# A change to a kernel

A Trainium2 kernel in raw Bass for eight cores. Each change is traced through the code before it is run; then its result is given, and at the end why.

## The inputs

From the reference program:

~~~python
D_MODEL = 1024
BATCH = 1
SEQ = 1024
DEPTH = 1
N_HEADS_A = 16
N_KV_A = 2
HEAD_DIM_A = 64
GROUP_A = N_HEADS_A // N_KV_A
CMP_BLOCK = 32
CMP_STRIDE = 16
CMP_HIDDEN = 128
SEL_BLOCK = 64
SEL_TOPK = 16
WINDOW = 512
Q_BLOCK = 128
N_HEADS_R = 4
KEY_DIM_R = 128
VAL_DIM_R = 256
RET_CHUNK = 128
D_FF = ((8 * D_MODEL + 767) // 768) * 256
ROPE_THETA = 10000.0
EPS = 1e-6
NEG = -1e30
BIG = 1e9
W_Q_A = N_HEADS_A * HEAD_DIM_A
W_KV_A = 3 * 2 * N_KV_A * HEAD_DIM_A
W_G_A = 3 * N_HEADS_A
W_Q_R = N_HEADS_R * KEY_DIM_R
W_K_R = N_HEADS_R * KEY_DIM_R
W_V_R = N_HEADS_R * VAL_DIM_R
W_G_R = N_HEADS_R * VAL_DIM_R
W_MERGE = 2 * D_MODEL
IN_WIDTHS = (W_Q_A, W_KV_A, W_G_A, W_Q_R, W_K_R, W_V_R, W_G_R, W_MERGE)
IN_SPLITS = tuple(int(v) for v in np.cumsum(IN_WIDTHS)[:-1])
N_IN = sum(IN_WIDTHS)
kernel_name = "nsa_retention_gated_hybrid_block"
_drawn_inputs = setup_inputs
def setup_inputs(seed: int = 0) -> dict:
    key = jax.random.key(seed)
    ks = jax.random.split(key, 20)
    f32 = jnp.float32
    L = DEPTH
    nrm = lambda k, shape, s: jax.random.normal(k, shape, f32) * s
    gain = lambda k: 1.0 + 0.1 * jax.random.normal(k, (L, D_MODEL), f32)
    cmp_in = CMP_BLOCK * HEAD_DIM_A
    return {
        "x": jax.random.normal(ks[0], (BATCH, SEQ, D_MODEL), f32),
        "g_pre_mix": gain(ks[1]),
        "w_in": nrm(ks[2], (L, D_MODEL, N_IN), D_MODEL ** -0.5),
        "cmp_pos_k": nrm(ks[3], (L, CMP_BLOCK, HEAD_DIM_A), 0.1),
        "cmp_w1_k": nrm(ks[4], (L, cmp_in, CMP_HIDDEN), cmp_in ** -0.5),
        "cmp_w2_k": nrm(ks[5], (L, CMP_HIDDEN, HEAD_DIM_A), CMP_HIDDEN ** -0.5),
        "cmp_pos_v": nrm(ks[6], (L, CMP_BLOCK, HEAD_DIM_A), 0.1),
        "cmp_w1_v": nrm(ks[7], (L, cmp_in, CMP_HIDDEN), cmp_in ** -0.5),
        "cmp_w2_v": nrm(ks[8], (L, CMP_HIDDEN, HEAD_DIM_A), CMP_HIDDEN ** -0.5),
        "w_branch_a": nrm(ks[9], (L, N_HEADS_A * HEAD_DIM_A, D_MODEL), (N_HEADS_A * HEAD_DIM_A) ** -0.5),
        "w_branch_b": nrm(ks[10], (L, N_HEADS_R * VAL_DIM_R, D_MODEL), (N_HEADS_R * VAL_DIM_R) ** -0.5),
        "w_out": nrm(ks[11], (L, D_MODEL, D_MODEL), D_MODEL ** -0.5),
        "g_post_mix": gain(ks[12]),
        "g_pre_ffn": gain(ks[13]),
        "w_ffn_gate": nrm(ks[14], (L, D_MODEL, D_FF), D_MODEL ** -0.5),
        "w_ffn_up": nrm(ks[15], (L, D_MODEL, D_FF), D_MODEL ** -0.5),
        "w_ffn_down": nrm(ks[16], (L, D_FF, D_MODEL), D_FF ** -0.5),
        "g_post_ffn": gain(ks[17]),
    }
def setup_inputs(seed=0):
    import zlib
    import numpy as np
    out = dict(_drawn_inputs(seed))
    spreads = {}
    factors = {'cmp_pos_k': 8.0}
    for name, (base, spread) in spreads.items():
        noise = np.random.default_rng([zlib.crc32(name.encode()), seed]).standard_normal(out[name].shape)
        drawn = base * np.exp(spread * noise) if base else spread * noise
        out[name] = __import__('jax').numpy.asarray(drawn.astype(out[name].dtype))
    for name, factor in factors.items():
        out[name] = (out[name] * factor).astype(out[name].dtype)
    return out
~~~

## The kernel

This version passes the check below. Parts that the changes do not touch are left out, as marked.

~~~python
from contextlib import ExitStack
import concourse.bass as bass
from concourse import mybir
F32 = mybir.dt.float32
FR = mybir.dt.float32r
ALU = mybir.AluOpType
ACT = mybir.ActivationFunctionType
AX = mybir.AxisListType
P = 128
CORES = 8
S = 1024
D = 1024
KC = D // P
CH = S // P
# ... lines 15 to 18 left out
DH = 64
# ... lines 20 to 26 left out
FCH = FF // 256
# ... lines 28 to 30 left out
BLOCK = 2048
B_KV, B_KR, B_KW, B_QA, B_GATE, B_QR, B_VR, B_FILL = 0, 2, 4, 5, 9, 10, 12, 16
FILLERS = ("gate",) * 2 + ("merge",) * 4 + ("b",) * 2
N_FILL, FIRST_B = len(FILLERS), FILLERS.index("b")
B_WA = B_FILL + 2 * N_FILL
B_WO, B_FFN = B_WA + 4, B_WA + 8
# ... lines 37 to 39 left out
NB = B_FFN + 3 * FCH
B_W1 = NB
ATT_SPLITS = range(B_FILL + 4, B_WA + 3)
POOL_SPLITS = [B_QA + 2, B_FILL + 1, B_FILL + 2, B_FILL + 3, *ATT_SPLITS, B_FFN + 2, *DOWN[:-3]]
WHOLE = (B_WO, B_WO + 1)
BLOCK_WIDTH = {b: KC * 48 if b == B_GATE else BLOCK for b in range(NB)}
DVE_HI = list(ATT_SPLITS)[1::2]
JOIN = {B_WO: 6, B_WO + 1: 7, B_WO + 2: 8}
SLOT, _round = list(range(6)), [0, 1, 2, 3]
for _b in range(6, NB):
    SLOT.append(JOIN[_b] if _b in JOIN else _round.pop(0))
    _round.append(SLOT[-1])
SLOT_USE = [SLOT[:b + 1].count(SLOT[b]) for b in range(NB)]
# ... lines 53 to 56 left out
C_ID = 48
C_MASK = C_ID + P
N_MASK = 2 * P + DH
C_W2K, C_W2V = C_MASK + N_MASK, C_MASK + N_MASK + P
# ... lines 61 to 63 left out
N_CONST = C_DEC + RH * P
def layer(nc, xt_d, x_d, w_d, const_d, rope_d, pad_d, gain_d, out_d):
    with ExitStack() as ctx:
        def sem(name):
            return ctx.enter_context(nc.semaphore(name))
        def tile(scope, name, shape, dt=F32):
            return scope.enter_context(nc.sbuf_tensor(name, [P, *shape], dt))
# ... lines 71 to 77 left out
        const = tile(ctx, "const_table", [N_CONST])
# ... lines 79 to 84 left out
        ps = ctx.enter_context(nc.psum_tensor("ps", [P, 8, HALF], F32))
        ident = const[:, C_ID:C_ID + P]
# ... lines 87 to 116 left out
        w1 = [tile(sc2a, f"cmp_w1_{c}", [BLOCK]) for c in "kv"]
# ... lines 118 to 121 left out
        kk = tile(sc2, "sel_k_hi_twice", [KV, S], FR)
        kkw = tile(sc2, "win_cmp_k_hi_twice", [KV, NWIN * P + DH], FR)
        klo = tile(sc2, "sel_k_lo_pad", [KV, S], FR)
        klw = tile(sc2, "win_cmp_k_lo_pad", [KV, NWIN * P + DH], FR)
        kch, kcl = kkw[:, :, NWIN * P:], klw[:, :, NWIN * P:]
        maskr = tile(sc2, "masks_r", [N_MASK], FR)
        identr = tile(sc2, "ident_r", [P], FR)
        gates = tile(sc2, "gates", [3 * HEADS])
        sc2b = ExitStack()
        kcs = tile(sc2b, "cmp_in_k", [KV, 16 * CPITCH])
        vcs = tile(sc2b, "cmp_in_v", [KV, 16 * CPITCH])
        qrow = tile(sc2b, "q_rows", [D])
        qt = tile(sc2b, "q_rope_part", [HALF])
        qrr = tile(sc2b, "ret_q_rows", [RH * P])
        GH = tile(sc2b, "ret_state_pre_hi", [KC, P], FR)
        GL = tile(sc2b, "ret_state_pre_lo", [KC, P], FR)
        vo = tile(sc2b, "ret_v_own", [2, DV])
        Rf = tile(sc2b, "ret_state", [2, DV])
        im = tile(sc2b, "ret_inner", [RH * P])
        qdT = tile(sc2b, "ret_q_T", [RH * P])
        kT = tile(sc2b, "ret_k_T", [RH * P])
        hb = tile(sc2b, "cmp_bias", [2])
        hid = tile(sc2b, "cmp_hidden", [2, KV * NCMP])
# ... lines 145 to 158 stand in the diff
        sco = ExitStack()
        vS = tile(sco, "sel_v_hi_lo", [CH, KV, P], FR)
        vW = tile(sco, "win_v_hi_lo", [NWIN, KV, P], FR)
        vC = tile(sco, "cmp_v_hi_lo", [KV, P], FR)
        sco.close()
        scb.close()
        scg = ExitStack()
        glog = tile(scg, "ret_gate", [D])
        scg.close()
        sc4 = ExitStack()
        turned = [(tile(sc4, f"rows_T_hi{i}", [KC, P], FR), tile(sc4, f"rows_T_lo{i}", [KC, P], FR)) for i in range(2)]
        slots += weight_slots(sc4, "late", 1)
        gain = tile(sc4, "gain_rows", [3, D])
        mixT = tile(sc4, "mix_T", [4, P])
        tile(sc4, "left_free", [256])
        tile(sc4, "gates_and_branches_in_place", [4 * D])
        slots += weight_slots(sc4, "last", 2)
        sc4a = ExitStack()
# ... lines 177 to 192 left out
        w1_loaded = [sem("cmp_w1_k_loaded"), sem("cmp_w1_v_loaded")]
        block_hi, block_hi_dve = sem("block_hi"), sem("block_hi_dve")
        block_lo, block_lo_pool = sem("block_lo"), sem("block_lo_pool")
        multiplied = sem("blocks_multiplied")
# ... lines 197 to 207 left out
        def n_mult(b):
            return b - 4
        def load_sp(sp, b):
            before = earlier(b)
            if before is not None and before < 5:
                sp.wait_ge(*((kv_done, CH) if before < B_KR else (kr_done, CH)))
            elif before is not None:
                sp.wait_ge(multiplied, n_mult(before))
            if b == B_WO:
                sp.wait_ge(multiplied, n_mult(B_FILL + 2 * FIRST_B - 1))
            elif b in JOIN:
                sp.wait_ge(att_s, 2 * HEADS)
            sp.dma_start(raw_of(b), w_d[b, :, 0:BLOCK_WIDTH[b]]).then_inc(raw_loaded[SLOT[b]], 16)
        def split_act(act, b):
            act.wait_ge(raw_loaded[SLOT[b]], 16 * SLOT_USE[b])
            nc.scalar.activation(split_of(b)[0], raw_of(b), ACT.Copy).then_inc(block_hi, 1)
        def half_split_act(act, b, half):
# ... lines 225 to 227 left out
            done = nc.scalar.activation(split_of(b)[0][:, at], raw_of(b)[:, at], ACT.Copy)
# ... lines 229 to 233 left out
        def wait_hi(engine, b):
            if b in DVE_HI:
                engine.wait_ge(block_hi_dve, DVE_HI.index(b) + 1)
            else:
                engine.wait_ge(block_hi, sum(e not in DVE_HI and e not in WHOLE for e in range(b + 1)))
# ... lines 239 to 255 left out
        def split_dve(dve, b):
            wait_hi(dve, b)
            hi, lo = split_of(b)
            nc.vector.tensor_tensor(lo, raw_of(b), hi.bitcast(F32), ALU.subtract).then_inc(block_lo, 1)
# ... lines 260 to 263 left out
        def project_pe(pe, out, xh, xl, b, n, per, k0=0, k1=KC, wait=True, count=True):
            for k in range(k0, k1):
# ... lines 266 to 273 left out
                if count and r == per - 1:
                    mm.then_inc(multiplied, 1)
# ... lines 276 to 325 left out
        def x_hi_act(act, c, first=False):
# ... lines 327 to 332 left out
            nc.scalar.activation(x_of(c)[0][:, k], xt[:, c % 2, k], ACT.Copy).then_inc(x_hi, 1)
# ... lines 334 to 341 left out
        def keys_hi_act(act, c):
# ... lines 343 to 345 left out
            nc.scalar.activation(kph[:, c % 2, :], key_rows(c), ACT.Copy).then_inc(kp_hi, 1)
        def rows_hi_act(act, c):
            if c >= 1:
                act.wait_ge(g_done, KC * c)
            nc.scalar.activation(xsh[:], xr[:, c % 2, :], ACT.Copy).then_inc(xs_hi, 1)
        def stage1_act(act):
# ... lines 352 to 355 left out
            nc.scalar.activation(split_of(0)[0][:, 0:BLOCK // 2], raw_of(0)[:, 0:BLOCK // 2], ACT.Copy).then_inc(first_hi, 1)
            x_hi_act(act, 0)
            act.wait_ge(raw_loaded[0], 16)
            nc.scalar.activation(split_of(0)[0][:, BLOCK // 2:], raw_of(0)[:, BLOCK // 2:], ACT.Copy).then_inc(block_hi, 1)
            for b in (1, 2, 3):
                split_act(act, b)
# ... lines 362 to 364 left out
            for c in range(CH):
# ... lines 366 to 370 left out
                for dst, at in ((vs, 2 * P), (vcr, 3 * P), (rows, 0)):
                    w = 2 * P if dst is rows else P
                    done = nc.scalar.activation(dst[:, c, :], ps[:, c % 2, at:at + w], ACT.Copy, scale=rstd[:, c:c + 1])
# ... lines 374 to 382 left out
                for h in range(RH):
                    at = slice(h * P, (h + 1) * P)
                    nc.scalar.activation(key_rows(c)[:, at], ps[:, 3 + c % 2, at], ACT.Copy,
                                         scale=kscale[:, c, h:h + 1]).then_inc(kr_out, 1)
                if c >= WIN0:
                    act.wait_ge(kw_done, c - WIN0 + 1)
                    nc.scalar.activation(wrows[:, :, c - WIN0, :], ps[:, 2, 0:2 * P].rearrange("p (a n) -> p a n", a=2), ACT.Copy,
# ... lines 390 to 396 left out
                if c in (1, 3):
                    split_act(act, B_KW if c == 1 else B_QA)
# ... lines 399 to 407 left out
        def x_scale_dve(dve, c):
# ... lines 409 to 412 left out
            decay = const[:, C_DK + RH * c:C_DK + RH * (c + 1)]
# ... lines 414 to 419 left out
        def state_dve(dve, c):
            for f in range(KC):
                i = KC * c + f
                dve.wait_ge(g_done, i + 1)
                g = const[:, C_GT + f:C_GT + f + 1]
# ... lines 425 to 436 left out
        def stage1_dve(dve):
# ... lines 438 to 446 left out
            for b in (1, 2, 3):
                split_dve(dve, b)
# ... lines 449 to 451 left out
            for c in range(CH):
# ... lines 453 to 466 left out
                if c in (1, 3):
                    split_dve(dve, B_KW if c == 1 else B_QA)
# ... lines 469 to 485 left out
        def x_gain_pool(pool, c, first=False):
# ... lines 487 to 491 left out
            g = const[:, C_GT + k.start:C_GT + k.stop].unsqueeze(2).to_broadcast([P, k.stop - k.start, P])
# ... lines 493 to 513 left out
        def stage1_sp(sp):
            def x_turned(c, k, loaded):
                sp.dma_start(xt[:, c % 2, k], xt_d[c, :, k.start * P:k.stop * P].rearrange("p (k n) -> p k n", n=P)).then_inc(loaded, 16)
            def x_rows(c):
                sp.dma_start(xr[:, c % 2, :], x_d[c * P:(c + 1) * P, :]).then_inc(xr_loaded[c % 2], 16)
            sp.dma_start(const[:, 0:C_ID], const_d[:, 0:C_ID]).then_inc(gains_loaded, 16)
            x_turned(0, x_part(0, True), x_first_loaded)
            sp.dma_start(raw_of(0)[:, 0:BLOCK // 2], w_d[0, :, 0:BLOCK // 2]).then_inc(first_loaded, 16)
            x_turned(0, x_part(0, False), xt_loaded[0])
            sp.dma_start(raw_of(0)[:, BLOCK // 2:], w_d[0, :, BLOCK // 2:]).then_inc(raw_loaded[0], 16)
            for b in (1, 2, 3):
                load_sp(sp, b)
            x_turned(1, x_part(1, False), xt_loaded[1])
            x_rows(0)
            sp.dma_start(rope[:], rope_d).then_inc(rope_loaded, 16)
            x_rows(1)
            sp.dma_start(const[:, C_ID:], const_d[:, C_ID:]).then_inc(consts_loaded, 16)
            for c in range(2, CH):
                sp.wait_ge(x_lo, x_n(c - 2))
                x_turned(c, x_part(c, False), xt_loaded[c % 2])
                sp.wait_ge(xs_lo, c - 1)
                x_rows(c)
                if c == 2:
                    load_sp(sp, 4)
                    load_sp(sp, 5)
        qa_out, gate_out, qr_out = sem("q_out"), sem("gate_out"), sem("ret_q_out")
        q_roped, qr_roped = sem("q_roped"), sem("ret_q_roped")
        t_done, t_act, t_dve = sem("turned"), sem("turned_act"), sem("turned_dve")
        pads_set, c2_set = sem("pads_set"), sem("stage2_consts_set")
# ... lines 543 to 555 left out
        def turn_pe(pe, i, sources):
# ... lines 557 to 561 left out
            for j, src in enumerate(sources):
                mm = nc.tensor.transpose(ps[:, t_bank(i), j * P:(j + 1) * P], src, ident)
# ... lines 564 to 566 left out
        def values_pe(pe, h):
# ... lines 568 to 574 left out
            project_pe(pe, ps[:, vr_bank(h), 0:DV], XH, XL, B_VR + h, DV, 8, count=False)
        def state_values_pe(pe, h):
            pe.wait_ge(gs_lo, h + 1)
            project_pe(pe, ps[:, vr_bank(h), DV:2 * DV], GH, GL, B_VR + h, DV, 8, wait=False)
        def hidden_of(t):
            return ps[:, t, 0:KV * (NCMP + 2)].rearrange("p (v n) -> p v n", v=KV)
        def mlp_pe(pe, t):
            pe.wait_ge(qa_out, t + 1)
            pe.wait_ge(w1_loaded[t], 16)
# ... lines 584 to 586 left out
            src = (kcs, vcs)[t]
            for j in range(16):
                at = 2 * j % 16 * CPITCH + j // 8
                mm = nc.tensor.matmul(hidden_of(t), w1[t][:, j * P:(j + 1) * P], src[:, :, at:at + NCMP + 2],
# ... lines 591 to 610 left out
        Q_BANKS, CMP_BANK = (2, 0), 1
        def turn_q_pe(pe, g):
            pe.wait_ge(q_roped, g + 1)
            pe.wait_ge(*((gate_out, 1) if g == 0 else (cmp_hid, 1)))
            for j in range(4):
                mm = nc.tensor.transpose(ps[:, Q_BANKS[g], j * P:(j + 1) * P],
                                         qrow[:, (4 * g + j) * P:(4 * g + j + 1) * P], ident)
            mm.then_inc(tq_done, 1)
        def stage2_pe(pe):
# ... lines 620 to 623 left out
            for g in range(2):
                pe.wait_ge(kv_out, OWN + g)
                project_pe(pe, ps[:, g, :], XH, XL, B_QA + 2 * g, HALF, 4)
# ... lines 627 to 656 left out
            nc.tensor.matmul(ps[:, CMP_BANK, 0:KV * NCMP], const[:, C_W2K:C_W2K + P], hid[:, 0, :], start=True, stop=True)
            for v in range(KV):
                mm = nc.tensor.matmul(ps[0:NCMP, CMP_BANK, 256 + v * DH:256 + (v + 1) * DH],
                                      hid[:, 1, v * NCMP:(v + 1) * NCMP], const[:, C_W2V:C_W2V + DH], start=True, stop=True)
# ... lines 661 to 673 left out
        def turned_keys_act(act, i):
            hi, _, at, w = turned_keys(i)
            act.wait_ge(t_done, i + 1)
            for v in range(KV):
                half = slice(64 * v, 64 * v + 64)
                done = nc.scalar.activation(hi[half, v, at], ps[half, t_bank(i), 0:w], ACT.Copy)
# ... lines 680 to 694 left out
        def turned_cmp_act(act, i):
            act.wait_ge(t_done, i + 1)
            nc.scalar.activation(turned_cmp(i)[:, 0], by_offset(i, slice(0, 64)), ACT.Copy).then_inc(t_act, 1)
# ... lines 698 to 700 left out
        def state_split_act(act, h):
            if h >= 1:
                act.wait_ge(multiplied, n_mult(B_VR + h - 1))
            else:
                act.wait_ge(g_added, KC * OWN)
            nc.scalar.activation(GH[:], G[:, :, h * P:(h + 1) * P], ACT.Copy).then_inc(gs_hi, 1)
# ... lines 707 to 709 left out
        def value_out_act(act, h):
            act.wait_ge(multiplied, n_mult(B_VR + h))
            if h >= 2:
                act.wait_ge(o_done, h - 1)
            nc.scalar.activation(vo[:, h % 2, :], ps[:, vr_bank(h), 0:DV], ACT.Copy, scale=rs_own).then_inc(vo_out, 1)
# ... lines 715 to 717 left out
        def hidden_act(act, t):
            act.wait_ge(cmp_mlp, t + 1)
            nc.scalar.activation(hb[:, t:t + 1], hidden_of(t)[:, 0, NCMP + 1:NCMP + 2], ACT.Copy).then_inc(cmp_hb, 1)
# ... lines 721 to 723 left out
        def o_out_act(act, h):
            act.wait_ge(o_done, h + 1)
            nc.scalar.activation(ret[:, h, :], ps[:, O_BANKS[h], 0:DV], ACT.Copy).then_inc(o_out, 1)
        def stage2_act(act):
            for b in range(B_QA + 1, B_GATE + 1):
                split_act(act, b)
# ... lines 730 to 732 left out
            act.wait_ge(multiplied, n_mult(B_QA + 1))
            act.wait_ge(aq_scale, 1)
            nc.scalar.activation(qrow[:, 0:HALF], ps[:, 0, :], ACT.Copy, scale=aqscale[:]).then_inc(qa_out, 1)
            split_act(act, B_QR)
            act.wait_ge(multiplied, n_mult(B_QA + 3))
            nc.scalar.activation(qrow[:, HALF:D], ps[:, 1, :], ACT.Copy, scale=aqscale[:]).then_inc(qa_out, 1)
            split_act(act, B_QR + 1)
# ... lines 740 to 742 left out
            split_act(act, B_VR)
            act.wait_ge(multiplied, n_mult(B_GATE))
            nc.scalar.activation(gates[:], ps[:, 2, 0:48], ACT.Copy, scale=rs_own).then_inc(gate_out, 1)
            state_split_act(act, 0)
            act.wait_ge(multiplied, n_mult(B_QR + 1))
            act.wait_ge(q_scale, 1)
            for h in range(RH):
                at = slice(h * P, (h + 1) * P)
                nc.scalar.activation(qrr[:, at], ps[:, 3, at], ACT.Copy, scale=qscale[:, h:h + 1]).then_inc(qr_out, 1)
            split_act(act, B_VR + 1)
            turned_keys_act(act, T_KW0)
            turned_keys_act(act, T_KW1)
            act.wait_ge(t_done, T_K + 1)
            nc.scalar.activation(kT[:, 0:256], ps[:, t_bank(T_K), 0:256], ACT.Copy).then_inc(t_act, 1)
            value_out_act(act, 0)
            state_split_act(act, 1)
            split_act(act, B_VR + 2)
            value_out_act(act, 1)
            state_split_act(act, 2)
            hidden_act(act, 0)
            act.wait_ge(t_done, T_Q + 1)
            nc.scalar.activation(qdT[:, 0:256], ps[:, t_bank(T_Q), 0:256], ACT.Copy).then_inc(t_act, 1)
            turned_q_act(act, 0)
            split_act(act, B_VR + 3)
# ... lines 767 to 775 stand in the diff
            nc.scalar.activation(kch[:, :, 0:NCMP], ps[:, CMP_BANK, 0:KV * NCMP].rearrange("p (v n) -> p v n", v=KV), ACT.Copy)\
                .then_inc(cmp_out, 1)
            nc.scalar.activation(vC[0:NCMP, :, 0:DH], ps[0:NCMP, CMP_BANK, 256:256 + P].rearrange("p (v n) -> p v n", v=KV),
                                 ACT.Copy).then_inc(cmp_out, 1)
            o_out_act(act, 0)
            o_out_act(act, 1)
            split_act(act, B_FILL + 2)
            value_out_act(act, 3)
            exp_act(act, 0, 0)
            exp_act(act, 0, 1)
            o_out_act(act, 2)
            split_act(act, B_FILL + 3)
            exp_act(act, 1, 0)
            o_out_act(act, 3)
            exp_act(act, 1, 1)
        def turned_q_act(act, g):
            act.wait_ge(tq_done, g + 1)
# ... lines 793 to 802 stand in the diff
                src = ps[64 * a:64 * a + 64, Q_BANKS[g], :].rearrange("p (h n) -> p h n", h=4)
                done = nc.vector.tensor_tensor(q2[64:128, 8 * g + a:8 * g + 8:2, :], src,
                                               q2[0:64, 8 * g + a:8 * g + 8:2, :].bitcast(F32), ALU.subtract)
            done.then_inc(q_lo, 1)
        def stats_dve(dve, h):
            dve.wait_ge(o_out, h + 1)
            nc.vector.bn_stats(bst[:, h, :], ret[:, h, :]).then_inc(bn, 1)
        def stage2_dve(dve):
            split_dve(dve, B_QA + 1)
            split_dve(dve, B_QA + 3)
            split_dve(dve, B_GATE)
            turned_keys_dve(dve, T_KS0)
            turned_cmp_dve(dve, T_KC0)
            turned_cmp_dve(dve, T_VC0)
            for t, x in enumerate((kcs, vcs)):
                pos = const[:, C_POS + 16 * t:C_POS + 16 * (t + 1)].rearrange("p (n r) -> p r n", n=2)
                for v in range(KV):
                    spare = x[0:64, v, :].rearrange("p (r e n) -> p r e n", e=2, n=CPITCH)[:, :, :, NCMP + 1:]
                    for e in range(2):
                        done = nc.vector.tensor_copy(spare[:, :, e, :], pos[64 * e:64 * e + 64])
                done.then_inc(cmp_pos, 1)
            split_dve(dve, B_QR)
            split_dve(dve, B_QR + 1)
# ... lines 826 to 834 stand in the diff
            turned_keys_dve(dve, T_KW1)
            dve.wait_ge(t_act, T_K + 1)
            nc.vector.tensor_copy(kT[:, 256:512], ps[:, t_bank(T_K), 256:512]).then_inc(t_dve, 1)
            state_out_dve(dve, 0)
            state_split_dve(dve, 1)
            split_dve(dve, B_VR + 2)
            for t in (klo, klw):
                nc.vector.memset(t[64:128].bitcast(F32), 0.0).then_inc(pads_set, 1)
            state_out_dve(dve, 1)
            state_split_dve(dve, 2)
            dve.wait_ge(t_act, T_Q + 1)
            nc.vector.tensor_copy(qdT[:, 256:512], ps[:, t_bank(T_Q), 256:512]).then_inc(t_dve, 1)
            turned_q_dve(dve, 0)
# ... lines 848 to 869 stand in the diff
            nc.vector.reciprocal(gates[:], gates[:]).then_inc(g_inv, 1)
            dve.wait_ge(g_inv, 1)
            nc.vector.tensor_scalar(gates[:, 0:48:3], gates[:, 0:48:3], const[:, C_VALID:C_VALID + 1], None, ALU.mult)\
                .then_inc(g_ok, 1)
            dve.wait_ge(g_ok, 1)
            dve.wait_ge(cmp_out, 2)
            dve.wait_ge(pads_set, 3)
            nc.vector.tensor_tensor(kcl[0:64, :, 0:NCMP], ps[0:64, CMP_BANK, 0:KV * NCMP].rearrange("p (v n) -> p v n", v=KV),
# ... lines 878 to 884 stand in the diff
            weights_dve(dve, 0, 0)
            weights_dve(dve, 0, 1)
            max_dve(dve, 1, 0)
            max_dve(dve, 1, 1)
            weights_dve(dve, 1, 0)
            weights_dve(dve, 1, 1)
        def norm_stats_dve(dve):
            dve.wait_ge(bn, RH)
            for h in range(RH):
                nc.vector.bn_aggr(mv[:, h, :], bst[:, h, :]).then_inc(agg, 1)
            dve.wait_ge(agg, RH)
            nc.vector.tensor_scalar(lnv[:, 0, :], mv[:, :, 1], EPS, None, ALU.add).then_inc(ln_ve, 1)
        def norm_dve(dve, h):
            if h == 0:
                dve.wait_ge(ln_std, 1)
                nc.vector.reciprocal(lnv[:, 2, :], lnv[:, 1, :]).then_inc(ln_rs, 1)
                dve.wait_ge(ln_rs, 1)
            nc.vector.tensor_scalar(ret[:, h, :], ret[:, h, :], mv[:, h, 0:1], lnv[:, 2, h:h + 1],
                                    ALU.subtract, ALU.mult).then_inc(ret_ln, 1)
        def norm_pool(pool):
            pool.wait_ge(ret_ln, RH)
            pool.wait_ge(r_silu, 1)
            flat = ret[:].rearrange("p h e -> p (h e)")
            nc.gpsimd.tensor_tensor(flat, flat, glog[:], ALU.mult).then_inc(r_y, 1)
        def stage2_pool(pool):
            split_pool(pool, B_QA + 2)
            pool.wait_ge(qa_out, 1)
            rope_pool(pool, qrow[:, 0:HALF], qt[:], const[:, C_ROPEA:C_ROPEA + 96], 8, 32, q_roped)
            for t, (i, x) in enumerate(((T_KC1, kcs), (T_VC1, vcs))):
                pool.wait_ge(t_act, i + 1)
# ... lines 915 to 923 stand in the diff
            pool.wait_ge(qr_roped, 1)
            pool.wait_ge(qa_out, 2)
            rope_pool(pool, qrow[:, HALF:D], qt[:], const[:, C_ROPEA:C_ROPEA + 96], 8, 32, q_roped)
            pool.wait_ge(pads_set, 2)
            for v in range(KV):
                pool.dma_start(klo[64:65, v, :], pad_d).then_inc(pads_loaded, 16)
                pool.dma_start(klw[64:65, v, 0:NWIN * P], pad_d[:, WIN0 * P:S]).then_inc(pads_loaded, 16)
            pool.wait_ge(t_act, T_KW1 + 1)
            for v in range(KV):
                there, here = slice(64 * (1 - v), 64 * (1 - v) + 64), slice(64 * v, 64 * v + 64)
                for x in (kk, kkw):
                    w = S if x is kk else NWIN * P
                    pool.dma_start(x[there, v, 0:w], x[here, v, 0:w]).then_inc(keys_twice, 16)
            for n, (x, v) in enumerate(((vs[:], vS), (wrows[:, 1], vW))):
                x = x.rearrange("p c (v d) -> p c v d", v=KV)
                nc.gpsimd.tensor_copy(v[:, :, :, 0:DH], x).then_inc(v_hi, 1)
                pool.wait_ge(v_hi, n + 1)
                nc.gpsimd.tensor_tensor(v[:, :, :, DH:P], x, v[:, :, :, 0:DH].bitcast(F32), ALU.subtract).then_inc(v_lo, 1)
        tq_done, q_hi, q_lo, q_set = sem("q_turned"), sem("q_hi"), sem("q_lo"), sem("q_rows_set")
        att_s, att_nm, att_exp = sem("att_scores"), sem("att_neg_max"), sem("att_exp")
# ... lines 944 to 946 left out
        y_T, y_hi, att_y = sem("att_y_T"), sem("att_y_T_hi"), sem("att_y_T_lo")
# ... lines 948 to 965 left out
            last_ = FILL_TO[-1] if s_ else KC
            taken_ = last_ % KC == 0 and s_ > 0 and (s_ == 1 or FILL_TO[-2] < last_ or
                                                     last_ // KC in (4, 5) and FILL_TO[-4] < last_)
            FILL_TO.append(last_ if taken_ or s_ == 0 else
                           min(round(KC + (FILL - KC) * (s_ + 1) / FILL_STEPS), (last_ // KC + 1) * KC, FILL))
        FILLED_AT = [-1] + [min(s_ for s_ in range(STEPS) if FILL_TO[s_] >= KC * (j + 1)) for j in range(1, N_FILL)]
        BLOCK_AT = [-1, -1] + [min(s_ for s_ in range(STEPS) if FILL_TO[s_] >= 4 * (i + 1)) for i in range(2, 2 * N_FILL)]
        SPLIT_AT = {b: BLOCK_AT[b - 4 - B_FILL] + 4 + (b == B_FILL + 5) for b in ATT_SPLITS}
        assert max(SPLIT_AT.values()) + 1 < STEPS
        NORM_AT, TURN_AT = FILLED_AT[1] + 1, (FILLED_AT[3] + 1, FILLED_AT[4] + 1)
        assert FILL_TO[-1] == FILL and TURN_AT[-1] < STEPS
        def scores_pe(pe, p, part):
            kv = p * KV // HEADS
            qa, qb = q2[:, p, :], q1[:, p % 4, :]
            def keys(out, k_hi, k_lo, masks):
                nc.tensor.matmul(out, qa, k_hi, start=True, stop=False)
                for col, w, m in masks:
                    nc.tensor.matmul(out[:, col:col + w], identr[:], m, start=False, stop=False)
# ... lines 984 to 990 stand in the diff
                keys(ps[:, 0, :], kk[:, kv, 0:HALF], klo[:, kv, 0:HALF], [])
                keys(ps[:, 1, :], kk[:, kv, HALF:S], klo[:, kv, HALF:S], [(3 * P, P, diag)]).then_inc(att_s, 1)
            else:
                keys(ps[:, 2, :], kkw[:, kv, 0:HALF], klw[:, kv, 0:HALF], [(0, P, edge)])
                keys(ps[:, 3, 0:P + DH], kkw[:, kv, HALF:], klw[:, kv, HALF:], [(0, P + DH, last)]).then_inc(att_s, 1)
        def probs_pe(pe, s):
            p, g = step(s)
            pe.wait_ge(*((att_exp, 3 * p + 1) if g < 2 else (att_p, p + 1)))
            if s >= 2:
                pe.wait_ge(pt_lo, s - 1)
            for j, (kind, kb) in enumerate(GROUPS[g]):
                w = DH if kind == "cmp" else P
                mm = nc.tensor.transpose(ps[0:w, T_BANK + s % 2, j * P:(j + 1) * P],
                                         (Ps if kind == "sel" else Pw)[:, p % 3, kb * P:kb * P + w], ident)
            if g == 3:
                mm = nc.tensor.transpose(ps[:, T_BANK + s % 2, 2 * P:3 * P], rg[:, p % 4, 1:2].to_broadcast([P, P]), ident)
            mm.then_inc(att_t, 1)
        def pv_pe(pe, u):
# ... lines 1009 to 1023 left out
        def fill_pe(pe, m0, m1):
            for m in range(m0, m1):
# ... lines 1026 to 1033 left out
                project_pe(pe, ps[:, F_BANK, :], hi, lo, B_FILL + 2 * j, HALF, 4, k, k + 1)
        def first_scores_pe(pe):
            pe.wait_ge(pads_loaded, 4 * 16)
            pe.wait_ge(keys_twice, 4 * 16)
            pe.wait_ge(c2_set, 6)
# ... lines 1039 to 1057 left out
        def probs_act(act, s):
# ... lines 1059 to 1063 left out
            if g == 3:
                if s >= 8:
                    act.wait_ge(y_sum, 2 * (s // 8) - 1)
                nc.scalar.activation(wsel[:, s % 2, :], ps[:, T_BANK + s % 2, 2 * P:3 * P], ACT.Copy).then_inc(w_sel, 1)
            nc.scalar.activation(pth[u % 2][:, s % 2, 0:w], ps[:, T_BANK + s % 2, 0:w], ACT.Copy).then_inc(pt_hi, 1)
# ... lines 1069 to 1076 left out
        def exp_act(act, p, part):
            def exp(kind, out, src):
                b = BR[kind]
                nc.scalar.activation(out, src, ACT.Exp, bias=nm[:, p % 2, b:b + 1],
# ... lines 1081 to 1086 left out
            if part == 0:
                exp("sel", Ps[:, p % 3, :], two_banks(0))
# ... lines 1089 to 1091 left out
        def fill_act(act, j):
            act.wait_ge(multiplied, n_mult(B_FILL + 2 * j + 1))
# ... lines 1094 to 1098 left out
            nc.scalar.activation(dst[:, at * HALF:(at + 1) * HALF], ps[:, F_BANK, :], ACT.Copy, scale=scale).then_inc(fill_out, 1)
        def pair_hi_act(act, pair):
            act.wait_ge(y_T, pair + 1)
            nc.scalar.activation(turned[1][0][:, pair, :], yT[:], ACT.Copy).then_inc(y_hi, 1)
        def pair_sum_dve(dve, pair):
# ... lines 1104 to 1110 left out
            for a in range(2):
                here, at = slice(64 * a, 64 * a + 64), slice(a * P, (a + 1) * P)
                for part, out in ((a, ya), (1 - a, yb)):
# ... lines 1114 to 1116 left out
        def pair_add(engine, ops, pair):
            engine.wait_ge(y_sum, 2 * pair + 2)
            if pair >= 1:
                engine.wait_ge(y_hi, pair)
                engine.wait_ge(att_y, pair)
            ops.tensor_tensor(yT[:], ya[:], yb[:], ALU.add).then_inc(y_T, 1)
        def pair_lo(engine, ops, pair):
            engine.wait_ge(y_hi, pair + 1)
            hi, lo = turned[1]
            ops.tensor_tensor(lo[:, pair, :], yT[:], hi[:, pair, :].bitcast(F32), ALU.subtract).then_inc(att_y, 1)
# ... lines 1127 to 1152 left out
        def max_dve(dve, p, part):
            i = p % 2
            dve.wait_ge(att_s, 2 * p + part + 1)
# ... lines 1156 to 1164 left out
                dve.wait_ge(att_exp, 3 * p + 1 + part + n)
                nc.vector.reciprocal(li[:, i, b:b + 1], ls[:, i, b:b + 1]).then_inc(att_c, 1)
            if p >= 4:
                dve.wait_ge(att_t, turned_by(p - 4, 1))
            for n, b in enumerate(branches):
                dve.wait_ge(att_c, 3 * p + 1 + part + n)
                nc.vector.tensor_scalar(rg[:, p % 4, b:b + 1], li[:, i, b:b + 1], 1e30, gates[:, 3 * p + b:3 * p + b + 1],
                                        ALU.min, ALU.mult).then_inc(att_w, 1)
        def weigh_pool(pool, p):
            pool.wait_ge(att_w, 3 * p + 3)
            for kind, at in (("win", slice(0, NWIN * P)), ("cmp", slice(NWIN * P, NWIN * P + DH))):
                x = Pw[:, p % 3, at]
                w = rg[:, p % 4, BR[kind]:BR[kind] + 1].to_broadcast([P, at.stop - at.start])
                done = nc.gpsimd.tensor_tensor(x, x, w, ALU.mult)
            done.then_inc(att_p, 1)
        def stage3_pool(pool):
            split_pool(pool, B_FILL + 1)
            for p in range(2):
                split_pool(pool, B_FILL + 2 + p)
# ... lines 1184 to 1190 stand in the diff
                    weigh_pool(pool, next_part(s - 1)[0])
                if s % 8 == 6 and s >= 8:
                    pair_lo(pool, nc.gpsimd, s // 8 - 1)
                if s == NORM_AT + RH:
                    norm_pool(pool)
                for b in SPLIT_AT:
                    if s in (SPLIT_AT[b], SPLIT_AT[b] + 1):
                        half_split_pool(pool, b, s - SPLIT_AT[b])
        def stage3_dve(dve):
            for s in range(STEPS):
                if s % 2 == 1 and s >= 3 and s - 2 + 8 <= STEPS:
                    weights_dve(dve, *next_part(s - 3))
                probs_dve(dve, s)
                if s % 2 == 0 and s + 8 < STEPS:
                    max_dve(dve, *next_part(s))
                for b in DVE_HI:
                    if s == SPLIT_AT[b] - 1:
                        hi_dve(dve, b)
# ... lines 1209 to 1232 left out
        def rows_pe(pe, i, src):
            if i >= 1:
                pe.wait_ge(tr_lo, i if i < 3 else i - 1)
            for j in range(4):
                mm = nc.tensor.transpose(ps[:, ROW_BANKS[i], j * P:(j + 1) * P],
                                         src[:, (4 * (i % 2) + j) * P:(4 * (i % 2) + j + 1) * P], ident)
# ... lines 1239 to 1248 left out
        def rows_act(act, i):
            hi, _, bank = turned_of(i)
            act.wait_ge(tr, i + 1)
            nc.scalar.activation(mixT[:] if i == 2 else hi, bank, ACT.Copy).then_inc(tr_hi, 1)
# ... lines 1253 to 1256 left out
        def rows_project_pe(pe, which, b, bank, half, k0=0, k1=4):
# ... lines 1258 to 1264 left out
        def mix_whole_pe(pe, b, bank):
# ... lines 1266 to 1270 left out
            mm.then_inc(multiplied, 1)
# ... lines 1272 to 1275 left out
        def ffn_down_pe(pe, j):
# ... lines 1277 to 1289 left out
            mm.then_inc(multiplied, 1)
        def ffn_turn_pe(pe, j):
# ... lines 1292 to 1294 left out
            for t in range(2):
                mm = nc.tensor.transpose(ps[:, hidden_bank(j), t * P:(t + 1) * P], hd[:, j % 2, t * P:(t + 1) * P], ident)
            mm.then_inc(f_t, 1)
        def stage4_pe(pe):
            def turn_rows(i, done, src):
                pe.wait_ge(done, i % 2 + 1)
                rows_pe(pe, i, src)
            pe.wait_ge(att_exp, 3 * HEADS)
            pv_pe(pe, PV_GROUPS - 1)
            rows_project_pe(pe, "att", B_WA, 4, 0)
            rows_project_pe(pe, "att", B_WA + 1, 5, 0)
            rows_project_pe(pe, "att", B_WA + 2, 4, 1)
            rows_project_pe(pe, "att", B_WA + 3, 5, 1, 0, 3)
            turn_rows(2, mixed, mix)
            rows_project_pe(pe, "att", B_WA + 3, 5, 1, 3, 4)
            mix_whole_pe(pe, B_WO, 6)
            turn_rows(3, mixed, mix)
            mix_whole_pe(pe, B_WO + 1, 7)
            rows_project_pe(pe, "mix", B_WO + 2, 6, 1)
            rows_project_pe(pe, "mix", B_WO + 3, 7, 1)
# ... lines 1315 to 1332 left out
        def sq_act(act, src, col, junk, done):
            nc.scalar.activation(junk, src, ACT.Square, accum_out=tot[:, col:col + 1]).then_inc(done, 1)
        def sqrt_ready_act(act):
            nc.scalar.activation(tot[:, 15:16], const[:, C_VALID:C_VALID + 1], ACT.Sqrt).then_inc(sqrt_ready, 1)
        def ffn_splits(j):
            def until(i):
                return min(GATE_UP[i][1] + 5, NB - 3) if i < FCH - 1 else NB - 2
            return range(until(j - 1) if j else B_FFN + 6, until(j))
        def stage4_act(act):
            def splits(blocks):
                for b in blocks:
                    split_act(act, b)
            pair_hi_act(act, HEADS // 2 - 1)
            splits(range(ATT_SPLITS.stop, B_WO))
            sqrt_ready_act(act)
            rows_act(act, 2)
            splits(range(B_WO + 2, B_FFN))
            rows_act(act, 3)
            splits(range(B_FFN, B_FFN + 2))
            for g in range(2):
                act.wait_ge(multiplied, n_mult(B_WO + 2 + g))
                sq_act(act, ps[:, 6 + g, :], g, junk4[:, g * HALF:(g + 1) * HALF], o_sq)
            root_act(act, 0, o_sq, o_ms, o_rms)
            split_act(act, B_FFN + 2)
# ... lines 1357 to 1364 left out
            split_act(act, B_FFN + 5)
            for j in range(FCH):
                splits(ffn_splits(j))
                act.wait_ge(multiplied, n_mult(GATE_UP[j][1]))
# ... lines 1369 to 1375 left out
            splits(range(NB - 2, NB))
# ... lines 1377 to 1379 left out
            for g in range(2):
                act.wait_ge(*((first_out, 1) if g == 0 else (multiplied, n_mult(DOWN[-1]))))
# ... lines 1382 to 1388 left out
        def hidden_hi_act(act, j):
            act.wait_ge(f_t, j + 1)
            if j >= 2:
                act.wait_ge(multiplied, n_mult(DOWN[j - 2]))
            nc.scalar.activation(hth[:, j % 2, :], ps[:, hidden_bank(j), 0:256], ACT.Copy).then_inc(f_hi, 1)
# ... lines 1394 to 1404 left out
        def stage4_dve(dve):
            def splits(blocks):
                for b in blocks:
                    if b not in POOL_SPLITS:
                        split_dve(dve, b)
            def half(g):
                return slice(g * HALF, (g + 1) * HALF)
            splits(range(ATT_SPLITS.stop, B_WO))
            dve.wait_ge(m_sig, 1)
            for g in range(2):
                dve.wait_ge(multiplied, n_mult(B_WA + 2 + g))
# ... lines 1416 to 1419 left out
            split_dve(dve, B_WO + 2)
            rows_dve(dve, 3)
            splits((B_WO + 3, B_FFN))
# ... lines 1423 to 1434 left out
            split_dve(dve, B_FFN + 1)
# ... lines 1436 to 1442 left out
            split_dve(dve, B_FFN + 3)
# ... lines 1444 to 1458 left out
            for j in (FCH - 2, FCH - 1):
                split_dve(dve, NB - FCH + j)
# ... lines 1461 to 1470 left out
                nc.vector.scalar_tensor_tensor(out=y[:, half(g)], in0=y[:, half(g)], scalar=tot[:, 15:16],
                                               in1=x2[:, half(g)], op0=ALU.mult, op1=ALU.add).then_inc(e_y, 1)
        def stage4_pool(pool):
            pool.wait_ge(m_sig, 1)
            pool.wait_ge(pv_done, PV_GROUPS)
            nc.gpsimd.tensor_tensor(tb[:], ret[:].rearrange("p h e -> p (h e)"), mlog[:, D:2 * D], ALU.mult).then_inc(b_out, 1)
            pool.dma_start(gain[:, 1, :], gain_d[:, 1, :]).then_inc(late_loaded, 16)
            pool.dma_start(xown[:], x_d[OWN * P:S, :]).then_inc(late_loaded, 16)
            pool.dma_start(gain[:, 0, :], gain_d[:, 0, :]).then_inc(mid_loaded, 16)
            pool.wait_ge(late_loaded, 32)
            nc.gpsimd.tensor_tensor(xg[:], xown[:], gain[:, 1, :], ALU.mult).then_inc(x_gained, 1)
            pool.wait_ge(x_gained, 1)
            pool.wait_ge(mid_loaded, 16)
            nc.gpsimd.tensor_tensor(gain[:, 1, :], gain[:, 1, :], gain[:, 0, :], ALU.mult).then_inc(x_gained, 1)
            pool.dma_start(gain[:, 2, :], gain_d[:, 2, :]).then_inc(end_loaded, 16)
            for b in POOL_SPLITS:
                if b > B_WO:
                    split_pool(pool, b)
# ... lines 1489 to 1495 stand in the diff
                sp.dma_start(out_d[:, g * HALF:(g + 1) * HALF], y[:, g * HALF:(g + 1) * HALF]).then_inc(stored, 16)
            sp.wait_ge(stored, 32)
        @block.gpsimd
        def _(pool):
            stage1_pool(pool)
            stage2_pool(pool)
            stage3_pool(pool)
            stage4_pool(pool)
        @block.tensor
        def _(pe):
            stage1_pe(pe)
            stage2_pe(pe)
            stage3_pe(pe)
            stage4_pe(pe)
        @block.scalar
        def _(act):
            stage1_act(act)
            stage2_act(act)
# ... lines 1514 to 1521 left out
def kernel(**inputs):
# ... lines 1523 to 1561 left out
    assert len(blocks) == NB + 2
# ... lines 1563 to 1572 left out
    const = np.zeros((P, N_CONST), np.float32)
    const[:, C_GT:C_GT + KC] = a["g_pre_mix"][0].reshape(KC, P).T
    j_tok = np.arange(S).reshape(CH, P)
    dk = np.exp(log_g[None, None, :] * (OWN * P - 1.0 - j_tok)[:, :, None])
    dk[OWN] = 1.0
    const[:, C_DK:C_DK + RH * CH] = dk.transpose(1, 0, 2).reshape(P, -1)
    const[:, C_DQ:C_DQ + RH] = np.exp(log_g[None, :] * (i[:, None] + 1.0)) * P ** -0.5
    const[:, C_ID:C_ID + P] = np.eye(P)
    const[:, C_MASK:C_MASK + P] = np.where(i[None, :] > i[:, None], neg, 0)
    const[:, C_MASK + P:C_MASK + 2 * P] = np.where(i[None, :] <= i[:, None], neg, 0)
    const[:, C_W2K:C_W2K + P] = np.concatenate([a["cmp_w2_k"][0]] * 2, 1)
    const[:, C_W2V:C_W2V + DH] = a["cmp_w2_v"][0]
    const[:, C_POS:C_POS + 32] = np.concatenate([a[f"cmp_pos_{c}"][0].reshape(16, P).T for c in "kv"], 1)
    dec = np.where(i[None, None, :] >= i[None, :, None], np.exp(-log_g[:, None, None] * (i[None, :, None] + 1.0)), 0.0)
    const[:, C_DEC:C_DEC + RH * P] = dec.transpose(1, 0, 2).reshape(P, -1)
    maps = []
    for core in range(CORES):
        first = (OWN - core) * P
        xl = np.zeros((S, D), np.float32)
        xl[first:] = x[:S - first]
        pos = np.maximum(np.arange(S) - first, 0)
# ... lines 1594 to 1596 left out
        c = const.copy()
        c[:, C_MASK + 2 * P:C_MASK + N_MASK] = np.where(seen, 0, neg)
# ... lines 1599 to 1602 left out
        maps.append({
# ... lines 1604 to 1608 left out
            "pad": np.where(np.arange(S) < first, neg, np.float32(0)).reshape(1, S).astype(np.float32),
# ... lines 1610 to 1616 left out
    return np.concatenate([r.results[c]["out"] for c in range(CORES)], 0).reshape(1, S, D)
~~~

## The check

Each version is built for the chip and then run in the instruction-level simulator with its race detector on. The run must end, and the outputs must be finite and agree with the reference within bounds. A version can fail by a data race, a semaphore race, a deadlock, NaN or inf, wrong values, a read of memory that it has not written, or a refusal by the build. The simulator fills memory that was never written with NaN and refuses most reads of bytes that still belong to an earlier tile. The race detector takes semaphore waits and drains, with what follows from them, as order. Queue order serves between TensorE's matmuls and transposes, except in the row-tile case below; on another engine it does not order a compute instruction's write after an earlier compute instruction's read, whatever the distance. It also counts as data races, when nothing orders them, two engines on one PSUM bank and 32-partition quadrant, reads included; two matmuls from different row tiles of one tiling mode into one bank and quadrant; and two Pool instructions in which different Q7 cores both read or both write the same 16 partitions, the cores being counted from each operand's start partition. A wait on an engine's compute instruction covers its earlier compute instructions. Most reads of SBUF or PSUM bytes last written under another tensor's name are refused, padding included.

## Change 1, to the kernel above

~~~diff
--- before.py
+++ after.py
@@ -145,14 +145,14 @@
         sc2b.close()
         sc3 = ExitStack()
         q2 = tile(sc3, "q_hi_lo", [HEADS, P], FR)
+        Ps = tile(sc3, "probs_sel", [3, S])
+        ya, yb, yT = (tile(sc3, n, [P]) for n in ("att_y_near", "att_y_far", "att_y_T"))
         q1 = tile(sc3, "q_hi_one", [4, P], FR)
         Pw = tile(sc3, "probs_win_cmp", [3, NWIN * P + DH])
-        Ps = tile(sc3, "probs_sel", [3, S])
         pth.append(tile(sc3, "probs_T_hi_odd", [2, HALF], FR))
         ptl = [tile(sc3, f"probs_T_lo_{i}", [2, HALF], FR) for i in ("even", "odd")]
         nm, ls, li = (tile(sc3, n, [2, 3]) for n in ("neg_max", "row_sum", "row_sum_inv"))
         rg = tile(sc3, "row_weight", [4, 3])
-        ya, yb, yT = (tile(sc3, n, [P]) for n in ("att_y_near", "att_y_far", "att_y_T"))
         sc3.close()
         sc2.close()
         scv.close()
@@ -767,9 +767,9 @@
             turned_q_act(act, 1)
             value_out_act(act, 2)
             state_split_act(act, 3)
+            split_act(act, B_FILL)
             hidden_act(act, 1)
             nc.scalar.activation(gates[:], gates[:], ACT.Exp, scale=-1.0).then_inc(g_exp, 1)
-            split_act(act, B_FILL)
             split_act(act, B_FILL + 1)
             act.wait_ge(cmp_kv, 1)
             act.wait_ge(c2_set, 6)
@@ -793,10 +793,12 @@
             for a in range(2):
                 src = ps[64 * a:64 * a + 64, Q_BANKS[g], :].rearrange("p (h n) -> p h n", h=4)
                 nc.scalar.activation(q2[0:64, 8 * g + a:8 * g + 8:2, :], src, ACT.Copy).then_inc(q_hi, 1)
-        def query(engine, ops, p):
-            if p >= 4:
-                engine.wait_ge(att_s, 2 * (p - 4) + 2)
-            ops.tensor_copy(q1[0:64, p % 4, :], q2[0:64, p, :].bitcast(F32)).then_inc(q_set, 1)
+                if g == 0:
+                    act.wait_ge(q_roped, 2)
+                    nc.scalar.activation(q1[0:64, a:4:2, :], src[:, 0:2, :], ACT.Copy).then_inc(q_set, 2)
+        def query_pool(pool, p):
+            pool.wait_ge(att_s, 2 * (p - 4) + 2)
+            nc.gpsimd.tensor_copy(q1[0:64, p % 4, :], q2[0:64, p, :].bitcast(F32)).then_inc(q_set, 1)
         def turned_q_dve(dve, g):
             dve.wait_ge(q_hi, 2 * g + 2)
             for a in range(2):
@@ -826,9 +828,13 @@
             turned_keys_dve(dve, T_KS1)
             dve.wait_ge(kr_roped, CH)
             nc.vector.tensor_scalar(qscale[:], const[:, C_DQ:C_DQ + RH], rs_own, None, ALU.mult).then_inc(q_scale, 1)
-            split_dve(dve, B_VR)
             turned_cmp_dve(dve, T_KC1)
             turned_cmp_dve(dve, T_VC1)
+            split_dve(dve, B_VR)
+            nc.vector.tensor_copy(maskr[:, 0:P], const[:, C_MASK + P:C_MASK + 2 * P]).then_inc(c2_set, 1)
+            nc.vector.tensor_copy(maskr[:, P:2 * P], const[:, C_MASK:C_MASK + P]).then_inc(c2_set, 1)
+            nc.vector.tensor_copy(maskr[:, 2 * P:], const[:, C_MASK + 2 * P:C_MASK + N_MASK]).then_inc(c2_set, 1)
+            nc.vector.tensor_copy(identr[:], ident).then_inc(c2_set, 1)
             state_split_dve(dve, 0)
             split_dve(dve, B_VR + 1)
             turned_keys_dve(dve, T_KW0)
@@ -848,22 +854,17 @@
             dve.wait_ge(in_done, 1)
             nc.vector.tensor_tensor(im[:], ps[:, INNER_BANK, :], const[:, C_DEC:C_DEC + RH * P], ALU.mult).then_inc(im_out, 1)
             split_dve(dve, B_VR + 3)
-            nc.vector.tensor_copy(maskr[:, 0:P], const[:, C_MASK + P:C_MASK + 2 * P]).then_inc(c2_set, 1)
-            nc.vector.tensor_copy(maskr[:, P:2 * P], const[:, C_MASK:C_MASK + P]).then_inc(c2_set, 1)
-            nc.vector.tensor_copy(maskr[:, 2 * P:], const[:, C_MASK + 2 * P:C_MASK + N_MASK]).then_inc(c2_set, 1)
-            nc.vector.tensor_copy(identr[:], ident).then_inc(c2_set, 1)
             nc.vector.memset(vC[0:64].bitcast(F32), 0.0).then_inc(c2_set, 1)
             nc.vector.memset(kch.bitcast(F32), 0.0).then_inc(c2_set, 1)
             nc.vector.memset(kcl[0:64].bitcast(F32), 0.0).then_inc(pads_set, 1)
             turned_q_dve(dve, 1)
             state_out_dve(dve, 2)
             state_split_dve(dve, 3)
+            split_dve(dve, B_FILL)
             dve.wait_ge(cmp_mlp, 2)
             nc.vector.memset(q1[64:128].bitcast(F32), 0.0).then_inc(q_zero, 1)
             dve.wait_ge(q_zero, 1)
             nc.vector.memset(q1[64:65].bitcast(F32), 1.0).then_inc(q_one, 1)
-            for p in range(4):
-                query(dve, nc.vector, p)
             dve.wait_ge(g_exp, 1)
             nc.vector.tensor_scalar(gates[:], gates[:], 1.0, None, ALU.add).then_inc(g_one, 1)
             dve.wait_ge(g_one, 1)
@@ -878,7 +879,6 @@
                                     kch[0:64, :, 0:NCMP].bitcast(F32), ALU.subtract).then_inc(cmp_lo, 1)
             nc.vector.tensor_tensor(vC[0:NCMP, :, DH:P], ps[0:NCMP, CMP_BANK, 256:256 + P].rearrange("p (v n) -> p v n", v=KV),
                                     vC[0:NCMP, :, 0:DH].bitcast(F32), ALU.subtract).then_inc(cmp_lo, 1)
-            split_dve(dve, B_FILL)
             state_out_dve(dve, 3)
             max_dve(dve, 0, 0)
             max_dve(dve, 0, 1)
@@ -915,9 +915,6 @@
                 pool.wait_ge(t_dve, i + 1)
                 pool.wait_ge(cmp_pos, t + 1)
                 pool.dma_start(x[64:128, :, 0:15 * CPITCH], x[0:64, :, CPITCH:16 * CPITCH]).then_inc(cmp_up[t], 16)
-            pool.wait_ge(multiplied, n_mult(B_QA))
-            for t in range(2):
-                pool.dma_start(w1[t][:], w_d[B_W1 + t]).then_inc(w1_loaded[t], 16)
             pool.wait_ge(q_roped, 1)
             pool.wait_ge(qr_out, RH)
             rope_pool(pool, qrr[:], qt[:], const[:, C_ROPER:C_ROPER + 192], RH, 64, qr_roped)
@@ -984,7 +981,7 @@
                 return nc.tensor.matmul(out, qb, k_lo, start=False, stop=True)
             edge, diag, last = maskr[:, 0:P], maskr[:, P:2 * P], maskr[:, P:N_MASK]
             if part == 0:
-                pe.wait_ge(q_set, p + 1)
+                pe.wait_ge(q_set, max(p + 1, 4))
             if p >= 1:
                 pe.wait_ge(att_exp, 3 * p - 2 if part == 0 else 3 * p)
             if part == 0:
@@ -1184,7 +1181,7 @@
                 weigh_pool(pool, p)
             for s in range(STEPS):
                 if s % 4 == 1 and s // 4 + 4 < HEADS:
-                    query(pool, nc.gpsimd, s // 4 + 4)
+                    query_pool(pool, s // 4 + 4)
                 if s % 8 == 3 and s >= 8:
                     pair_add(pool, nc.gpsimd, s // 8 - 1)
                 if s % 4 == 3 and s + 6 < STEPS:
@@ -1489,7 +1486,13 @@
         @block.sync
         def _(sp):
             stage1_sp(sp)
-            for b in (*range(6, B_WA), B_WO, *range(B_WA, B_WA + 3), B_WO + 1, B_WO + 2, B_WA + 3, *range(B_WO + 3, NB)):
+            for b in range(6, B_FILL):
+                if b in (13, 15):
+                    sp.wait_ge(multiplied, n_mult(B_QA))
+                    t = (b - 13) // 2
+                    sp.dma_start(w1[t][:], w_d[B_W1 + t]).then_inc(w1_loaded[t], 16)
+                load_sp(sp, b)
+            for b in (*range(B_FILL, B_WA), B_WO, *range(B_WA, B_WA + 3), B_WO + 1, B_WO + 2, B_WA + 3, *range(B_WO + 3, NB)):
                 load_sp(sp, b)
             for g in range(2):
                 sp.wait_ge(e_y, g + 1)
~~~

### Trace

1. Hunks in order.
- sc3 tiles: `Ps`, `ya, yb, yT` now come directly after `q2`; `q1` and `Pw` follow. The set and sizes are unchanged, the addresses move.
- `stage2_act`: `split_act(act, B_FILL)` moves ahead of `hidden_act(act, 1)`.
- `turned_q_act`: for g = 0 it also writes `q1[0:64]` from PSUM bank `Q_BANKS[0]` = 2, after `q_roped` 2, adding 2 to `q_set` per half. `query` becomes `query_pool`.
- `stage2_dve`: the `maskr` and `identr` copies and `split_dve(B_VR)` move, `split_dve(B_FILL)` moves up, and the four DVE queries go.
- `stage2_pool`: the `w1` loads leave; the SP queue now issues them before blocks 13 and 15.
- `scores_pe`: waits `q_set` for `max(p + 1, 4)`.
- `stage3_pool`: calls the renamed function.

2. Addresses, counted from the sc2b base. The spare slice takes columns NCMP+1 onward in pairs, so CPITCH is 66 with NCMP 63. `kcs` is 0..8448, `vcs` ..16896, `qrow` ..20992, `qt` ..23040, `qrr` ..25088, `GH` ..29184, `GL` ..33280 (before any padding). New sc3: `q2` 0..8192, `Ps` ..20480, `ya/yb/yT` ..22016, `q1` ..24064, then `Pw` (8448 bytes with NWIN 5) ..32512. So `q1` lies over `qt` and the first half of `qrr`; formerly it lay over `vcs`.

3. Does the early `q1` write meet a live `qt` or `qrr`? ACT waits `act.wait_ge(t_done, T_Q + 1)` just before `turned_q_act(act, 0)`, and the turned rows behind `qdT` come from the retention queries, so that reading of `qrr` is over (the source list of T_Q is left out). `qt` is used by three ropes on Pool; the last adds to `q_roped`, and `act.wait_ge(q_roped, 2)` covers it and the earlier Pool work. For the low half the bytes are free.

4. The DVE `q1[64:128]` memsets: DVE has earlier waited `q_hi` 2 in `turned_q_dve(0)`. The second `q_hi` increment comes from an ACT instruction issued behind the wait on `q_roped` 2, so the same order reaches DVE. The memsets touch partitions 64 to 127 and ACT writes 0 to 63: no overlap.

5. `Ps` over `vcs` and `qrow`: before `exp_act(0, 0)` ACT has passed `tq_done` 2 (both `qrow` reads) and `cmp_mlp` 2 (both MLPs). `Pw` over `GH`/`GL`: `value_out_act(act, 3)` waits `multiplied` for B_VR+3, and since `values_pe` has `count=False`, that count comes from `state_values_pe`, the last reader. These close.

6. The values of `q1`: for a = 0, `src[:, 0:2, :]` holds heads 0 and 2, written to slots `0:4:2`; for a = 1, heads 1 and 3 go to slots 1 and 3. This matches `q2`'s head order `a:8:2`. The dtype is FR through a Copy, as for the high half in `q2`. An ACT read of PSUM partitions 64..127 writing SBUF 0..63 is the same form as the `q2` line.

7. `q_set` counts: 2 + 2 = 4 from ACT, then one per Pool query. Could a Pool increment stand in for an ACT one? `query_pool(4)` waits `att_s` 2, which PE gives only after its wait of 4. Trip p = 4 needs 5, p = 15 needs 16; 4 + 12 = 16. It closes.

8. The PSUM side of the new ACT reads. In loop order ACT issues:
 - a = 0: `q2` copy, `q_hi` becomes 1; wait `q_roped` 2; `q1` copy from bank 2, partitions 0..63.
 - a = 1: `q2` copy, `q_hi` becomes 2; `q1` copy from bank 2, partitions 64..127, `q_set` becomes 4.

 DVE has `dve.wait_ge(q_hi, 2 * g + 2)`, which is 2 for g = 0, then two subtractions whose `src` is `ps[64 * a:64 * a + 64, Q_BANKS[g], :]`. Is DVE kept off bank 2 until the last ACT read ends? A wait on `q_hi` 2 covers the a = 1 `q2` copy and everything before it, so the a = 0 `q1` copy is covered. The a = 1 `q1` copy is issued after that increment and adds only to `q_set`.

9. Follow it on. Does DVE wait on `q_set`, or on anything later from ACT, before its a = 1 subtraction? The printed path is `dve.wait_ge(t_act, T_Q + 1)`, the `qdT` copy, `turned_q_dve(dve, 0)`; the function holds only the `q_hi` wait, and the only printed wait on `q_set` is PE's. In the other direction, ACT waits on nothing from DVE between the two copies. So ACT reading bank 2, partitions 64..127 (quadrants 2 and 3), and DVE reading the same bank and quadrants are unordered. The Trainium skill's PSUM page says that two engines on one bank and quadrant collide, ScalarE reads against VectorE reads included. Before the change the last ACT access to bank 2 here was the one carrying the second `q_hi` increment.

10. Does timing excuse it? DVE first works on partitions 0..63, so the two a = 1 reads may not coincide on a given run. The detector judges by semaphore order, however, and no semaphore gives it.

11. Remaining places.
 - B_FILL split: ACT and DVE both still take B_FILL after B_VR+3, and ACT takes it before B_FILL+1, so the `block_hi` numbering stays. Its slot was last used by block 12, multiplied well before; no cycle shows.
 - `w1` on SP: `multiplied` must reach `n_mult(5)` = 1. Before t = 0, block 12's load has already waited for block 8, and before t = 1 block 14's for block 10. PE needs `w1` only in `mlp_pe`, so no wait closes a ring. What `w1`'s bytes held in stage 1, and whether Pool still touches it, lies in left-out lines.
 - `maskr`/`identr` copies: `c2_set` still totals 6. The scope's bytes beneath them are also in left-out lines.
 - The late weight slots over sc3: their offsets are not printed, so whether moving `Ps` puts live bytes under a slot cannot be formed.

12. Weighing. The certain fault is in steps 8 and 9: the a = 1 `q1` copy on ACT reads PSUM bank 2 unordered with DVE's a = 1 subtraction. It comes in stage 2, before the scores and ahead of any late slot hazard. The `w1` and slot questions are only possible. No step found a deadlock or wrong count. The forecast is a data race in the form of a PSUM bank conflict.

Verdict before the run: it fails with a data race (chance of passing: 6 in 100).

### Result

The version failed with a data race.

~~~text
PsumBankConflict: PSUM bank conflict (core 0): DVE READ(ps) and the earlier Activation READ(ps) both use PSUM bank 2, partitions 64-95, and nothing orders them: the earlier instruction is Activation instruction #149 and engine DVE is only synchronized with Activation instructions through #148.
Prior Instruction I-3927 : ACT Activation out=[dt.float32r@q_hi_one_set+128:[[512, 64], [256, 2], [1, 128]]] in=[dt.float32@ps_set+263168:[[4096, 64], [1, 256]], 0, 1, 0] func=ActivationFunctionType.Copy  update:S[q_rows_set]+=2
Current Instruction I-4888 : DVE TensorTensor out=[dt.float32r@q_hi_lo_set+131200:[[2048, 64], [256, 4], [1, 128]]] in=[dt.float32@ps_set+263168:[[4096, 64], [1, 512]], dt.float32@q_hi_lo_set+128:[[2048, 64], [256, 4], [1, 128]]] op=AluOpType.subtract  update:S[q_lo]++1
~~~

## Trying a fix

Steps 8 and 9 found this: Activation #149 is the a = 1 copy into `q1`, reading `ps` bank 2 after the `q_hi` increment of #148, and DVE's subtraction waits only through #148. DVE must also wait for `q_set` 4; that keeps `q_set` behind both `q2` copies.

~~~diff
--- before.py
+++ after.py
@@ -802,4 +802,6 @@
         def turned_q_dve(dve, g):
             dve.wait_ge(q_hi, 2 * g + 2)
+            if g == 0:
+                dve.wait_ge(q_set, 4)
             for a in range(2):
                 src = ps[64 * a:64 * a + 64, Q_BANKS[g], :].rearrange("p (h n) -> p h n", h=4)
~~~

The wait covers both `q1` copies, so DVE enters bank 2 after ACT's last read. ACT waits for nothing from DVE between the copies, so no ring appears. Pool's later `q_set` increments follow `att_s` 2 and hence the counted four. PE no longer gets the `q1` memsets through `q_set`, but its write to bank 1 needs `cmp_lo`, which follows them. The unprinted scopes under `maskr`, `w1` and the late slots are the remaining risk. Chance of passing: 80 in 100.

The patched version passed the check.

The pass confirms that the wait on `q_set` 4 orders DVE behind ACT's last read of bank 2; the patched version was not run on a chip. The patch cures the fault. It gives up DVE's a = 0 subtraction overlapping the a = 1 `q1` copy; the wait could stand before the a = 1 subtraction alone. That PE needs `cmp_lo` before it writes bank 1 was a guess at left-out lines.

## Why change 1 failed

The rule comes from the check: two engines on one PSUM bank and 32-partition quadrant, reads included, need an order, and a wait on an engine's compute instruction covers that instruction and its earlier compute instructions, not its later ones. Before the change the `q2` copy with the second `q_hi` increment was ACT's last read of the bank there, so DVE's wait covered all of them.

On a chip the hazard is real by the Trainium skill's PSUM page: a ScalarE read colliding with a VectorE read in one bank and quadrant raises `PSUM_COLLISION` and mostly returns wrong data. DVE does its a = 0 half first, so whether the two overlap on a given run is a matter of timing (not run).

The trace in hindsight. The forecast was right, and by the real cause. Steps 8 and 9, which decided it, hold.

Recounted: `q1` at 22016 to 24064 lies over the second half of `qt` (step 2 says `qt` without that limit) and the first half of `qrr`; `q_set` is 4 from ACT plus 12 from Pool, 16. On step 2's own layout, `q1` formerly took 8192 to 10240, which is the last 256 bytes of `kcs` as well as part of `vcs`. The new `Ps` starts on those same 256 bytes, and `Pw` also covers the second half of `qrr`; step 5 names neither. Its waits cover both: `cmp_mlp` 2 for `kcs`, and the earlier wait on T_Q, as in step 3, for `qrr`.

Step 2's layout assumed NCMP 63 and NWIN 5, whose definitions are not printed. Steps 3 and 11 leaned on left-out lines for T_Q's sources, `w1`'s earlier bytes and the late slots. No step noted that `q_set`, once ACT gives it, no longer carries DVE's `q1` memsets to PE; what PE waits for instead is not printed. The patched version keeps those parts and passes, which settles these doubts for the check only.

To carry over. When a second access to a PSUM bank and quadrant is added beside an existing one, check that the increment the next engine waits for sits on the last of the accesses or on a later compute instruction of that engine, or that another wait or a drain, with what follows from them, gives the order, since a wait on a compute instruction covers that instruction and the engine's earlier compute instructions, not its later ones.
